# A change to a kernel

A Trainium2 kernel in raw Bass. Each change is traced through the code before it is run; then its result is given, and at the end why.

## The inputs

From the reference program:

~~~python
D_MODEL = 1024
BATCH = 1
SEQ = 256
DEPTH = 1
D_MIX = D_MODEL
D_LRU = D_MIX // 2
D_ATTN = D_MIX - D_LRU
N_LRU_BLOCKS = 8
LRU_BLOCK = D_LRU // N_LRU_BLOCKS
CONV_WIDTH = 4
LRU_C = 8.0
N_HEADS = 8
HEAD_DIM = D_ATTN // N_HEADS
MOBA_BLOCK = 256
MOBA_TOPK = 3
Q_CHUNK = 32
REL_BUCKETS = 32
REL_MAX_DIST = 128
N_GROUPS = 4
EXPERTS_PER_GROUP = 8
N_EXPERTS = N_GROUPS * EXPERTS_PER_GROUP
EXPERT_TOPK = 2
D_EXPERT = 256
MOE_ROWS = 128
LN_EPS = 1e-5
DEEPNORM_ALPHA = (2.0 * DEPTH) ** 0.25
DEEPNORM_BETA = (8.0 * DEPTH) ** -0.25
N_MOD = 6
D_IN_PROJ = 2 * D_LRU + 3 * D_ATTN
DEPTH_2 = 4
N_MIXERS = 3
N_SUB = 3
NORM_EPS = 1e-6
D_FF = 2816
MACARON_W = 0.5
N_A = (DEPTH_2 + 2) // 3
N_B = (DEPTH_2 + 1) // 3
N_C = DEPTH_2 // 3
N_A_VRES = max(N_A - 1, 0)
RW_HEAD = 64
RW_HEADS = D_MODEL // RW_HEAD
RW_DECAY_LORA = max(32, int(round(1.8 * D_MODEL ** 0.5 / 32)) * 32)
RW_AAA_LORA = max(32, int(round(1.8 * D_MODEL ** 0.5 / 32)) * 32)
RW_GN_EPS = 64e-5
MB_GROUPS = 8
def setup_inputs(seed=0):
    out = dict(first_inputs(seed))
    for name, value in second_inputs(seed + 1).items():
        if name != "x":
            out[name + "_2"] = value
    return out
def setup_inputs(seed=0):
    import zlib
    import numpy as np
    out = dict(_drawn_inputs(seed))
    spreads = {}
    factors = {'b_ada': 3.141,
     'conv_b': 7.651,
     'w_gate_a': 2.778,
     'b_gate_a': 8.0,
     'b_gate_x': 8.0,
     'norm_lru_g': 8.0,
     'norm_attn_g': 8.0,
     'b_router_group': 8.0,
     'b_router_expert': 26.595,
     'rw_w1_2': 8.0,
     'rw_w2_2': 8.0,
     'rw_a0_2': 6.151,
     'rw_k_k_2': 3.685,
     'rw_k_a_2': 3.339,
     'rw_ln_w_2': 5.434,
     'rw_ln_b_2': 8.0,
     'rw_v0_2': 64.0,
     'rw_v1_2': 21.52,
     'mb_conv_b_2': 7.457,
     'mb_D_2': 3.614,
     'mb_norm_g_2': 4.056,
     'sw_q_norm_2': 8.0,
     'sw_k_norm_2': 8.0,
     'sw_sinks_2': 64.0,
     'rw_v2_2': 8.0}
    for name, (base, spread) in spreads.items():
        noise = np.random.default_rng([zlib.crc32(name.encode()), seed]).standard_normal(out[name].shape)
        drawn = base * np.exp(spread * noise) if base else spread * noise
        out[name] = jnp.asarray(drawn.astype(out[name].dtype))
    for name, factor in factors.items():
        out[name] = (out[name] * factor).astype(out[name].dtype)
    return out
~~~

## The kernel

This version passes the check below. Parts that the changes do not touch are left out, as marked.

~~~python
from contextlib import ExitStack
import numpy as np
import concourse.bass as bass
from concourse import mybir
P = 128
SEQ = 256
D = 1024
KC = D // P
D_LRU, D_ATTN = 512, 512
HEADS_A, HEAD = 8, 64
REL_BUCKETS, REL_MAX_DIST = 32, 128
N_GROUPS, PER_GROUP = 4, 8
# ... lines 13 to 21 left out
MB_INNER, MB_GROUPS, MB_STATE, MB_HEADS = 2 * D, 8, 128, 32
# ... lines 23 to 96 left out
    place, fill, last = {}, [], {}
# ... lines 98 to 111 left out
    rows, at = [], 0
    for u in range(len(fill)):
        rows.append(None if u in repeated else at)
# ... lines 115 to 179 left out
    place, at = {}, 0
# ... lines 181 to 188 left out
        at, n = place[name]
# ... lines 190 to 214 left out
    at, n = place["router_b"]
# ... lines 216 to 222 left out
    place, at = {}, 0
# ... lines 224 to 231 left out
        at, n = place[name]
# ... lines 233 to 268 left out
        self.sem = nc.semaphore(name).__enter__()
        self.before = 0
        self.made = 0
    def count(self, n):
        self.made += n
        return n
    def at(self, k):
        return self.before + k
# ... lines 277 to 280 left out
        self.rows, _ = stream_rows(place, fill)
# ... lines 282 to 284 left out
        at = nc.sbuf_base
# ... lines 286 to 288 left out
        at = nc.sbuf_base
        self.bufs = sb("bufs", [P, 10, 2048])
# ... lines 291 to 295 left out
        at = nc.sbuf_base
# ... lines 297 to 305 left out
        self.by_token = sb("by_token", [P, 8])
# ... lines 307 to 309 left out
        self.state = sb("state", [P, 2, 512])
        self.narrow = self.state[:, 0, :].rearrange("p (b t) -> p b t", b=2)
        self.psum = nc.alloc_psum_tensor("banks", [P, 8, 512], F32)
# ... lines 313 to 324 left out
        at, n = const_plan()[0][name]
        return self.consts[:, at:at + n]
    def load_const(self, sync, name, dst):
        at, n = const_plan()[0][name]
# ... lines 329 to 332 left out
        at, n = column_plan()[0][name]
        return self.cols[:, at:at + n]
    def event(self, name):
        if name not in self.names:
            self.names[name] = Event(self.nc, name)
        return self.names[name]
# ... lines 339 to 360 left out
        unit, at, n, _ = self.place[key]
# ... lines 362 to 383 left out
    unit, at, n, _ = core.place[key]
# ... lines 385 to 392 left out
    unit, at, n, _ = core.place[key]
# ... lines 394 to 396 left out
def weight_parts(core, b, key, slots, kcs=KC):
    unit, at, n, _ = core.place[key]
# ... lines 399 to 404 left out
def project_split(core, pe, b, key, slots, x, out, done, kcs=KC):
# ... lines 406 to 410 left out
        last = three_products(pe, out, [part[:, k, :] for part in w], [part[:, k, :] for part in x], k == 0, k == kcs - 1)
    core.used(pe, key, last, done)
def project_first_pair(core, pe, keys, slots, x, bank, arrived, done, kcs=KC, per=1):
# ... lines 414 to 430 left out
def chain(core, eng, name):
    s = core.event(f"{name}_step")
    def link(instruction):
        instruction.then_inc(s.sem, s.count(1))
        eng.wait_ge(s.sem, s.made)
        return instruction
    return link
# ... lines 438 to 440 left out
        def _(sync):
            s = core.event("stored")
            sync.dma_start(out.rearrange("(c p) t -> p c t", p=P), core.x[:]).then_inc(s.sem, s.count(16))
            sync.wait_ge(s.sem, s.at(16))
# ... lines 445 to 456 left out
        self.core, self.c_row = core, core.bufs[:, 3, D:2 * D]
# ... lines 458 to 469 left out
        at = 4 * LATER_HALVES[i // 4] + i % 4
# ... lines 471 to 477 left out
        core, part = self.core, slice(at, at + KC)
# ... lines 479 to 483 left out
    rows = [core.bufs[:, 1 + q, :] for q in range(2)]
# ... lines 485 to 512 left out
        def _(act):
            act.wait_ge(c_loaded.sem, c_loaded.at(16))
            act.activation(c_row, c_row, ACT.Silu).then_inc(silu_ready.sem, silu_ready.count(1))
            act.wait_ge(consts_loaded.sem, consts_loaded.at(16))
            act.activation(core.zeros[:].rearrange("p (a t) -> p a t", t=P), core.const("zeros").unsqueeze(1).to_broadcast([P, 4, P]), ACT.Copy)
            center_on_scalar(core, act, cent, squares, centered, squared)
            root_of_tokens(core, act)
            for h in range(HEADS_A):
                act.wait_ge(distances.sem, distances.at(h + 1))
                act.activation(rows[h // 4][:, (h % 4) * 512:(h % 4 + 1) * 512], bank(h), ACT.Copy)\
                    .then_inc(copied.sem, copied.count(1))
        @block.gpsimd
        def _(pool):
            pair_sums(core, pool, squares, squared, core.event("x_paired"), per=2)
# ... lines 527 to 569 left out
def pair_sums(core, pool, squares, squared, paired, per=1, offset=0, pairs=KC // 2):
# ... lines 571 to 574 left out
def token_sums(core, pe, rows, bank, arrived, summed, n=KC, per=1, first=0):
# ... lines 576 to 596 left out
        last = pe.matmul(core.psum[:, bank, 0:SEQ], core.const("ones"), rows[:, c, :], start=(c == 0), stop=(c == KC - 1))
    last.then_inc(summed.sem, summed.count(1))
def spread_tokens(core, pe, column, bank, spread, at=0):
    for t in range(2):
        last = pe.matmul(core.psum[:, bank, at + t * P:at + (t + 1) * P],
                         core.by_token[:, column + t:column + t + 1].to_broadcast([P, P]), core.const("ident"),
                         start=True, stop=True)
# ... lines 604 to 606 left out
        at = t * heads + 2 * c
        last = pe.matmul(core.psum[:, bank, at:at + 2], rows[:, c, t * P:(t + 1) * P], core.const("heads")[:, 0:P:HEAD], start=True, stop=True)
# ... lines 609 to 616 left out
def root_of_tokens(core, act, turn=0, n=2):
# ... lines 618 to 620 left out
def inverse_root_of_tokens(core, dve, bank, count, eps, turn=0, n=2):
# ... lines 622 to 627 left out
    def __init__(self, core, kind, squares, bank, eps=NORM_EPS, turn=0):
        self.core, self.kind, self.squares, self.bank, self.eps, self.turn = core, kind, squares, bank, eps, turn
# ... lines 630 to 635 left out
        core = self.core
# ... lines 637 to 671 left out
def center_stage(core, cent, squares, gain, shift, dst, mean_bank, pre=None, then=None, next_bank=6, before=None, beside=None):
# ... lines 673 to 675 left out
        after = NextNorm(core, then, squares, next_bank, turn=1) if then else None
        center_paired = core.event("center_paired")
        @block.tensor
        def _(pe):
            inverse = core.event("inverse")
            token_sums(core, pe, squares[:, 0:KC:2, :], 4, center_paired, summed, n=KC // 2)
            pe.wait_ge(inverse.sem, inverse.at(1))
            spread_tokens(core, pe, 2, ROOT_BANK, spread)
            if after:
                after.on_tensor(pe)
        @block.scalar
        def _(act):
            center_on_scalar(core, act, cent, squares, centered, squared)
            root_of_tokens(core, act)
            for c in range(KC):
                apply_shift(core, act, dst, cent, shift, c, shifted)
                if c and then == "root":
                    after.square(act, c - 1)
            if then == "root":
                after.square(act, KC - 1)
                root_of_tokens(core, act, turn=1)
        @block.gpsimd
        def _(pool):
            if beside:
                beside(pool)
            pair_sums(core, pool, squares, squared, center_paired, per=2)
            if after:
                after.on_gpsimd(pool)
# ... lines 704 to 724 left out
        def _(pool):
            later.load(pool, LATER_SUMS["output"][0:4])
        @block.tensor
        def _(pe):
            inverse = core.event("inverse")
            token_sums(core, pe, squares, 4, squared, summed, n=n)
            token_sums(core, pe, squares, 6, squared, summed, n=n, first=n)
            pe.wait_ge(inverse.sem, inverse.at(1))
            for q in range(2):
                spread_tokens(core, pe, 2 + 2 * q, ROOT_BANK, spread, at=q * SEQ)
        @block.scalar
        def _(act):
            for c in range(KC):
                act.activation(squares[:, c, :], rows[:, c, :], ACT.Square).then_inc(squared.sem, squared.count(1))
            root_of_tokens(core, act, n=4)
        @block.vector
        def _(dve):
            for number in LATER_SUMS["pair_norm"]:
                later.sum(dve, number)
            dve.wait_ge(summed.sem, summed.at(2))
            inverse_root_of_tokens(core, dve, 4, float(n * P), LN_EPS, n=4)
            dve.wait_ge(spread.sem, spread.at(2))
            for c in range(KC):
                dve.scalar_tensor_tensor(rows[:, c, :], rows[:, c, :], gains[c // n][:, c % n:c % n + 1],
                                         core.psum[:, ROOT_BANK, (c // n) * SEQ:(c // n + 1) * SEQ], ALU.mult, ALU.mult)
    core.end_stage()
def glu_stage(core, key, n, src, residual, ada=None, shift=None, early=0, pre=None, then=None, next_key=None, ahead=None):
    nc = core.nc
    unit0 = core.place[(key, 0)][0]
    work = core.bufs[:, 8, :]
# ... lines 755 to 759 left out
    after = NextNorm(core, then, core.buf(6), 0) if then else None
# ... lines 761 to 798 left out
        def _(sync):
            if ranges:
                sync.dma_start(c_row, core.c_rows[1:2, :].to_broadcast([P, D])).then_inc(c_loaded.sem, c_loaded.count(16))
            core.load_ahead(sync, (key, n - 1))
# ... lines 803 to 957 left out
            def _(pool):
                after.on_gpsimd(pool)
# ... lines 960 to 1087 left out
    core.split_early = len(ahead[0]) if ahead else 0
# ... lines 1089 to 1114 left out
        def _(pool):
            pool.wait_ge(rows_stored.sem, rows_stored.made)
            later.load(pool, LATER_SUMS["recurrence"])
        @block.sync
        def _(sync):
            core.load_ahead(sync, None, SLOTS - 1)
            sync.wait_ge(u_low.sem, u_low.at(KC))
            core.load_ahead(sync, ("gate_x", 0))
# ... lines 1123 to 1200 left out
def lru_stage(core, xc, y_act, out, r, i, a, th, u, bias, later):
    lam, s = core.col("lam"), core.small
    neg, pos, e, t, z, sp, c8, nc8 = (s[:, 4 * k:4 * k + 4] for k in range(8))
    with core.nc.Block() as block:
        gate_sums, sigmoids, small_exp, small_in, rates, decays, roots, root_in = (
# ... lines 1206 to 1209 left out
        def _(sync):
            for t in range(2):
                for h in range(HEADS_A):
                    src = bass.AP(core.scratch.tensor, h * 2 * SEQ + (SEQ - 1) - t * P, [[HEADS_A * 2 * SEQ - 1, P], [1, SEQ]])
                    sync.dma_start(bias[:, h, t, :], src).then_inc(read.sem, read.count(16))
            sync.wait_ge(read.sem, read.at(16 * 16))
        @block.tensor
        def _(pe):
            for g, key in enumerate(("gate_a", "gate_x")):
                w = core.weights(pe, (key, 0)).rearrange("p (c m) -> p c m", c=4)
                for c in range(4):
                    last = pe.matmul(bank(g)[:, c, :], w[:, c, :], xc[:, c, :], start=True, stop=True)
                core.used(pe, (key, 0), last, gate_sums)
# ... lines 1223 to 1261 left out
def attention_stage(core, heads, q, k, v, bias, out, s_buf, p_buf, pt_buf, sinks=None, beside=None):
# ... lines 1263 to 1266 left out
    with core.nc.Block() as block:
        scored, maxed, exped, normed, turned, turned_sb, attended, stored = (
# ... lines 1269 to 1271 left out
            def _(pool):
                beside(pool)
# ... lines 1274 to 1333 left out
        def _(act):
# ... lines 1335 to 1344 left out
            def turned_copy(h):
                act.wait_ge(turned.sem, turned.at(h + 1))
                if h >= 2:
                    act.wait_ge(attended.sem, attended.at(h - 1))
                act.activation(pt_buf(h), bank(1, h), ACT.Copy).then_inc(turned_sb.sem, turned_sb.count(1))
# ... lines 1350 to 1365 left out
    after = NextNorm(core, "mean", None, 6)
# ... lines 1367 to 1372 left out
        def _(pool):
            later.load(pool, LATER_SUMS["output"][4:11])
            later.load(pool, LATER_SUMS["center"])
        @block.sync
        def _(sync):
            core.load_ahead(sync, ("w_out", KC - 1))
        @block.tensor
        def _(pe):
            project_first_pair(core, pe, keys[0:2], w_slots, (high, low), core.psum[:, 0, :], u_low, projected, per=2)
            for b in range(2, KC):
                project_split(core, pe, b, keys[b], w_slots, (high, low), y[:, b, :], projected)
            after.on_tensor(pe)
        @block.scalar
        def _(act):
            for c in range(0, KC, 2):
                act.activation(high[:, c:c + 2, :], merged[:, c:c + 2, :], ACT.Copy).then_inc(u_high.sem, u_high.count(1))
                if c in (0, 2):
                    weight_high(core, act, c // 2, keys[c // 2], w_slots, projected)
            for b in range(2, KC):
                weight_high(core, act, b, keys[b], w_slots, projected)
# ... lines 1393 to 1414 left out
def output_stage(core, key, n, rows, high, low, slots, residual, pre, next_key=None):
    y = core.psum[:, 0:4, :].rearrange("p b (c t) -> p (b c) t", t=SEQ)
    after = NextNorm(core, "root", core.buf(9), 4)
# ... lines 1418 to 1421 left out
    with core.nc.Block() as block:
# ... lines 1423 to 1426 left out
        def _(sync):
            core.load_ahead(sync, keys[-1])
        @block.tensor
        def _(pe):
            project_first_pair(core, pe, keys[0:2], slots, (high, low), core.psum[:, 0, :], u_low, projected, kcs=n, per=2)
            for b in range(2, KC):
                project_split(core, pe, b, keys[b], slots, (high, low), y[:, b, :], projected, kcs=n)
            after.on_tensor(pe)
# ... lines 1435 to 1448 left out
        def _(pool):
            after.on_gpsimd(pool)
        @block.vector
        def _(dve):
# ... lines 1453 to 1462 left out
            for b in range(next_early):
                dve.wait_ge(w_high.sem, w_high.at(KC + b + 1))
                dve.tensor_tensor(w_split[:, b, 1, :], piece(b), w_split[:, b, 0, :].bitcast(F32), ALU.subtract).then_inc(w_low.sem, 1)
# ... lines 1466 to 1471 left out
def moe_stage(core, u, residual, gate):
# ... lines 1473 to 1479 left out
    at = 2 * n
# ... lines 1481 to 1509 left out
    turned = lambda j: core.psum[:, 2 + (j + 1) % 2, 0:SEQ]
# ... lines 1511 to 1513 left out
    after = NextNorm(core, "mean", None, 0)
# ... lines 1515 to 1531 left out
    with nc.Block() as block:
# ... lines 1533 to 1543 left out
        def _(sync):
            core.load_ahead(sync, ("router", 0))
            sync.dma_start(gate_c_row, core.c_rows[0:1, :].to_broadcast([P, D])).then_inc(c_loaded.sem, c_loaded.count(16))
            sync.dma_start(c_row, core.c_rows[1:2, :].to_broadcast([P, D])).then_inc(c_loaded.sem, c_loaded.count(16))
            core.load_ahead(sync, None, unit0 + N_EXPERTS)
            sync.wait_ge(index_ready.sem, index_ready.at(1))
            core.group_base = sync.value_load(core.group_index[0:1, 0:1], min_val=0, max_val=G - 1) * E + core.rows[unit0]
            core.load_ahead(sync, ("moe", units - 1))
        @block.tensor
        def _(pe):
# ... lines 1554 to 1560 left out
            def weight(number, j, b, columns):
# ... lines 1562 to 1677 left out
        def _(act):
# ... lines 1679 to 1685 left out
            def hidden_high(j):
# ... lines 1687 to 1689 left out
                act.activation(h_split[:, j % 2, 0, :], turned(j), ACT.Copy).then_inc(h_high.sem, h_high.count(1))
# ... lines 1691 to 1736 left out
            act.activation(ge, ge, ACT.Exp).then_inc(softened.sem, softened.count(1))
# ... lines 1738 to 1740 left out
            act.activation(ed, ed, ACT.Exp).then_inc(softened.sem, softened.count(1))
# ... lines 1742 to 1774 left out
        def _(pool):
            for i in range(2 * WINDOWS - 2):
                pool.wait_ge(y_scaled.sem, y_scaled.at(i + 1))
                rows = core.x[:, 4 * (i % 2):4 * (i % 2) + 4, :].rearrange("p c t -> p (c t)")
                pool.tensor_tensor(rows, rows, scaled_y, ALU.add).then_inc(x_added.sem, x_added.count(1))
        @block.vector
        def _(dve):
# ... lines 1782 to 1827 left out
            dve.tensor_tensor(ge, lg, bc(gtop, G), ALU.subtract).then_inc(soft_in.sem, soft_in.count(1))
# ... lines 1829 to 1852 left out
            dve.tensor_tensor(ed, m2, m1, ALU.subtract).then_inc(soft_in.sem, soft_in.count(1))
# ... lines 1854 to 1897 left out
def first_block(core, x_in):
# ... lines 1899 to 1908 left out
    bias = core.buf(8, 2).rearrange("p (h a) t -> p h a t", h=HEADS_A)
    lru_stage(core, xc, y_act, lru_out, core.spare[:].rearrange("p (c t) -> p c t", t=SEQ), core.buf(6)[:, 0:4, :], core.buf(6)[:, 4:8, :],
              core.buf(4)[:, 0:4, :], core.buf(4)[:, 4:8, :], bias, later)
    rows = lambda x, h: x[HEAD * (h % 2):HEAD * (h % 2) + HEAD, h // 2, :]
# ... lines 1913 to 1936 left out
    center_stage(core, core.buf(1), core.buf(2), core.gain, sh2, u, 7, before=shift_sums)
    moe_stage(core, u, residual(g2), g2)
    center_stage(core, core.buf(0), core.buf(1), core.col("ln2_g"), core.col("ln2_b"), core.x, 0, first_gain, "root")
def window_projection_stage(core, rows, shift, qk, v_tok, squares, gains):
# ... lines 1941 to 1943 left out
    with core.nc.Block() as block:
# ... lines 1945 to 1947 left out
        heads = 24
# ... lines 1949 to 1957 left out
        def _(sync):
            core.load_ahead(sync, ("sw_v", 0))
            core.load_const(sync, "band", core.bufs[:, 7, D:D + 2 * SEQ])
        @block.tensor
        def _(pe):
# ... lines 1963 to 1983 left out
            for c in range(12):
                spread_by_token(core, pe, spread_bank(c), values, c, heads).then_inc(spread.sem, spread.count(1))
# ... lines 1986 to 2044 left out
    rows = lambda x, c, h: x[HEAD * (h % 2):HEAD * (h % 2) + HEAD, c, :]
# ... lines 2046 to 2055 left out
def rwkv_wide_stage(core, n, h, dx, xs, outs, narrow_inputs, shift):
# ... lines 2057 to 2065 left out
    with core.nc.Block() as block:
# ... lines 2067 to 2074 left out
        def _(sync):
            core.load_ahead(sync, keys[-1])
        @block.gpsimd
        def _(pool):
            for c in range(KC):
                pool.wait_ge(shifted.sem, shifted.at(c + 1))
                pool.tensor_tensor(dx[:, c, 1:], h[:, c, :SEQ - 1], h[:, c, 1:], ALU.subtract)
                pool.tensor_scalar(dx[:, c, 0:1], h[:, c, 0:1], -1.0, None, ALU.mult)\
                    .then_inc(dx_ready.sem, dx_ready.count(1))
# ... lines 2084 to 2158 left out
        def _(dve):
# ... lines 2160 to 2169 left out
            def low_pair(job, q):
                dve.wait_ge(x_high.sem, x_high.at(KC + 4 * (job - 1) + q + 1))
                dve.tensor_tensor(lows[job][:, 2 * q:2 * q + 2, :], xs(job)[:, 2 * q:2 * q + 2, :],
                                  highs[job][:, 2 * q:2 * q + 2, :].bitcast(F32), ALU.subtract).then_inc(x_low.sem, x_low.count(1))
# ... lines 2174 to 2217 left out
        at = RW_HEADS - 2 - 2 * c
        last = pe.matmul(out, slide[:, at:at + RW_HEADS], x[:, c, :], start=(c == 0), stop=(c == KC - 1))
# ... lines 2220 to 2223 left out
        last = pe.matmul(out[base:base + HEAD, c * SEQ:(c + 1) * SEQ],
                         core.const("ident")[0:RW_HEADS, h:h + 1].to_broadcast([RW_HEADS, HEAD]), by_head, start=True, stop=True)
    return last
def rwkv_scale_stage(core, n, h, dx, x_w, x_g, x_a, r, k, v, lw, a, g):
# ... lines 2228 to 2236 left out
    rate = -float(np.exp(-0.5))
# ... lines 2238 to 2241 left out
        sig = {x: core.event(x) for x in names}
# ... lines 2243 to 2250 left out
        def _(sync):
            core.load_ahead(sync, None, core.place[(f"g2{n}", 1)][0] + SLOTS - 1)
            if n == 0:
                sync.wait_ge(sig["v_first_stored"].sem, sig["v_first_stored"].made)
        @block.gpsimd
        def _(pool):
            pool.memset(narrow[32:HEAD, 1, :], 0.0)
            made(pool.memset(narrow[HEAD:P, 1, :], 0.0), "padded")
# ... lines 2259 to 2419 left out
def rwkv_chunk_stage(core, r, k, v, a, b, squares, wides, tails, rest, centering):
# ... lines 2421 to 2432 left out
    state = core.state[:, 0, :].rearrange("p (c m) -> p c m", m=HEAD)
# ... lines 2434 to 2453 left out
    with core.nc.Block() as block:
# ... lines 2455 to 2458 left out
        sig = {x: core.event(x) for x in names}
# ... lines 2460 to 2464 left out
        def _(pe):
# ... lines 2466 to 2487 left out
            def turn_k_and_b(n, g):
                if n:
                    wait(pe, "y_sb", through(n - 1, g))
                    wait(pe, "state_sb", through(n - 1, g))
# ... lines 2492 to 2504 left out
            def products_with_k(n, g, part):
                if part == 0:
                    wait(pe, "turned_sb", through(n, g))
# ... lines 2508 to 2655 left out
        def _(act):
            def copy(out, src, waited, count, signal):
# ... lines 2658 to 2684 left out
            def y_copies(n):
                for g in both:
                    here = lambda x: x[:, 4 * g:4 * g + 4, n * P:(n + 1) * P]
                    y = banks(g)[:, 0, :].rearrange("p (c t) -> p c t", c=4)
                    wait(act, "y_sums", through(n, g))
# ... lines 2690 to 2711 left out
        def _(pool):
            for n in range(2):
                for level in range(1, LEVELS):
                    for g in both:
                        if level == 1:
                            wait(pool, "ab_sb", through(n, g))
                        if n or level > 1:
                            wait(pool, "level_x", level_through(n, g, level) - 2)
                        done(pool.tensor_tensor(masked[g], ab_[g], above[:, level, :].unsqueeze(1).to_broadcast([P, 8, HALF]), ALU.mult),
                             "level_mask")
        @block.vector
        def _(dve):
# ... lines 2724 to 2746 left out
            def k_copies(n, part):
                for g in both:
                    wait(dve, "k_products", 4 * n + 2 * part + g + 1)
                    heads = slice(4 * part, 4 * part + 4)
# ... lines 2751 to 2775 left out
            def states():
                for g in both:
                    wait(dve, "state_sums", g + 1)
# ... lines 2779 to 2783 left out
                for g in both:
                    wait(dve, "state_sb", g + 1)
# ... lines 2786 to 2789 left out
            done(dve.scalar_tensor_tensor(centering, core.const("heads"), -1.0 / HEAD, ident, ALU.mult, ALU.add), "padded")
# ... lines 2791 to 2818 left out
def rwkv_norm_stage(core, n, y, cent, squares, bonus, g, out, loads):
    values = core.small[:, 256:256 + 2 * RW_HEADS]
    pair = lambda x, q: x[:, 2 * q:2 * q + 2, :]
    with core.nc.Block() as block:
# ... lines 2823 to 2827 left out
        def _(sync):
            core.load_ahead(sync, None, loads)
        @block.tensor
        def _(pe):
            for c in range(KC):
                last = sums_by_token(core, pe, squares, c, 5, RW_HEADS)
            last.then_inc(summed.sem, summed.count(1))
            pe.wait_ge(inverse.sem, inverse.at(1))
            for c in range(KC):
                spread_by_token(core, pe, root_bank(c), values, c, RW_HEADS).then_inc(spread.sem, spread.count(1))
        @block.scalar
        def _(act):
            def with_bias(q):
                for c in (2 * q, 2 * q + 1):
                    last = act.activation(bonus[:, c, :], bonus[:, c, :], ACT.Identity, bias=core.col(f"ln_b{n}")[:, c:c + 1])
                last.then_inc(bonus_ready.sem, bonus_ready.count(1))
            with_bias(0)
            act.wait_ge(scaled.sem, scaled.at(1))
            act.activation(values, values, ACT.Sqrt).then_inc(rooted.sem, rooted.count(1))
            for q in range(1, KC // 2):
                with_bias(q)
# ... lines 2849 to 2869 left out
def rwkv(core, i):
# ... lines 2871 to 2878 left out
    rwkv_chunk_stage(core, r, k, v, core.buf(0), a, core.buf(2), idle, [tail[:, q * 2048:(q + 1) * 2048] for q in range(2)],
                     [core.bufs[:, 1, 0:1024], core.bufs[:, 1, 1024:2048], core.spare[:]], core.small[:, 512:512 + P])
# ... lines 2881 to 2883 left out
def mamba_projection_stage(core, rows, shift, z, xbc, raw, dt_raw):
# ... lines 2885 to 2889 left out
    with core.nc.Block() as block:
# ... lines 2891 to 2895 left out
        def _(sync):
            core.load_ahead(sync, ("mb_in", 2 * pairs))
        @block.tensor
        def _(pe):
# ... lines 2900 to 2908 left out
            for part in range(2):
                for k in range(KC):
                    last = pe.matmul(core.psum[0:MB_HEADS, 7, 0:SEQ], w[:, k, :], u[part][:, k, :].bitcast(F32),
# ... lines 2912 to 2914 left out
        def _(act):
# ... lines 2916 to 2918 left out
            def first_taps(q):
                act.wait_ge(evacuated.sem, evacuated.at(z_pairs + q + 1))
                for c in (2 * q, 2 * q + 1):
                    e = act.activation(xbc[:, c, :], raws[q % 3][:, c % 2, 0:SEQ], ACT.Identity,
                                       bias=core.col("mb_conv_b")[:, c:c + 1], scale=core.col("mb_conv_w")[:, c:c + 1])
# ... lines 2924 to 2951 left out
        def _(dve):
            link = chain(core, dve, "dve")
# ... lines 2954 to 2980 left out
                    else:
                        taps(q, 2)
                        taps(q, 3)
            dve.wait_ge(projected.sem, projected.at(2 * pairs + 1))
            dve.tensor_copy(dt_raw, core.psum[0:MB_HEADS, 7, 0:SEQ])
    core.end_stage()
def mamba_prepare_stage(core, x, b, x_tok, b_tok, work, dt_raw, acum, by_token):
    H = MB_HEADS
    rows = lambda q: work[0:H, q * SEQ:(q + 1) * SEQ]
    e, t, s, dt, decay, pos = (rows(q) for q in range(6))
# ... lines 2991 to 2998 stand in the diff
            for n, (src, dst, ck, q) in enumerate(groups):
                if n >= 7:
                    pe.wait_ge(turned_sb.sem, turned_sb.at(n - 6))
# ... lines 3002 to 3009 stand in the diff
        def _(act):
            act.wait_ge(exp_in.sem, exp_in.at(1))
            act.activation(a_neg, core.col("mb_A_log")[0:H, :], ACT.Exp)
            act.activation(e, e, ACT.Exp).then_inc(exped.sem, exped.count(1))
            act.wait_ge(acum_ready.sem, acum_ready.at(1))
            act.activation(decay[:, 0:P], acum[:, 0:P], ACT.Exp, bias=acum[:, P - 1:P], scale=-1.0)\
                .then_inc(decay_ready.sem, decay_ready.count(1))
            for n, (src, dst, ck, q) in enumerate(groups):
                act.wait_ge(turned.sem, turned.at(n + 1))
                act.activation(dst[:, ck, 4 * q * P:4 * (q + 1) * P], core.psum[:, n % 7, :], ACT.Copy)\
                    .then_inc(turned_sb.sem, turned_sb.count(1))
        @block.vector
        def _(dve):
            link = chain(core, dve, "dve")
            link(dve.tensor_scalar(dt_raw, dt_raw, core.col("mb_dt_bias")[0:H, :], None, ALU.add))
            link(dve.tensor_scalar(pos, dt_raw, 0.0, None, ALU.max))
            dve.scalar_tensor_tensor(e, dt_raw, -1.0, dt_raw, ALU.mult, ALU.min).then_inc(exp_in.sem, exp_in.count(1))
            dve.wait_ge(exped.sem, exped.at(1))
            log1p_series(dve, link, dt, e, t, s)
            link(dve.tensor_tensor(dt, dt, pos, ALU.add))
            link(dve.tensor_scalar(t, dt, a_neg, -1.0, ALU.mult, ALU.mult))
            for ck in range(2):
# ... lines 3032 to 3048 stand in the diff
    upto = core.const("causal")[:, P:2 * P]
    values = core.small[:, 256:256 + 2 * MB_GROUPS]
    with core.nc.Block() as block:
        gated, squared, summed, scaled, rooted, inverse, spread = (
# ... lines 3053 to 3059 stand in the diff
        def _(pe):
            def pairs_and_rows(g):
                if g:
                    pe.wait_ge(sig["cb_sb"].sem, sig["cb_sb"].at(g))
                for a in range(2):
                    now = slice(a * P, (a + 1) * P)
# ... lines 3066 to 3072 stand in the diff
                                     start=True, stop=True)
                last.then_inc(sig["row_sums"].sem, sig["row_sums"].count(1))
            def square_sums(g):
                pe.wait_ge(squared.sem, squared.at(g + 1))
                for t in range(2):
                    for c in (2 * g, 2 * g + 1):
                        last = pe.matmul(core.psum[:, 5, t * MB_GROUPS + g:t * MB_GROUPS + g + 1], z[:, c, t * P:(t + 1) * P],
                                         core.const("ones")[:, 0:1], start=(c == 2 * g), stop=(c == 2 * g + 1))
                return last
            def state_sums(g):
                pe.wait_ge(sig["xw_sb"].sem, sig["xw_sb"].at(g + 1))
                if g:
                    pe.wait_ge(sig["state_sb"].sem, sig["state_sb"].at(g))
                pe.matmul(core.psum[:, 3, 0:4 * HEAD], b_tok[:, 0, g * P:(g + 1) * P], xw, start=True, stop=True)\
                    .then_inc(sig["state_sums"].sem, sig["state_sums"].count(1))
            pairs_and_rows(0)
            state_sums(0)
            pairs_and_rows(1)
# ... lines 3091 to 3096 stand in the diff
                if g:
                    pe.wait_ge(sig["y_sb"].sem, sig["y_sb"].at(g))
                for h in range(4):
                    base = HEAD * (h % 2)
# ... lines 3101 to 3107 stand in the diff
                if g + 2 < MB_GROUPS:
                    pairs_and_rows(g + 2)
                if g:
                    square_sums(g - 1)
            square_sums(MB_GROUPS - 1).then_inc(summed.sem, summed.count(1))
            pe.wait_ge(inverse.sem, inverse.at(1))
            for g in range(MB_GROUPS):
                for t in range(2):
                    at = t * MB_GROUPS + g
                    last = pe.matmul(spread_bank(g)[:, t * P:(t + 1) * P], values[:, at:at + 1].to_broadcast([P, P]), core.const("ident"),
                                     start=True, stop=True)
                last.then_inc(spread.sem, spread.count(1))
        @block.scalar
        def _(act):
            def square(g):
# ... lines 3123 to 3135 stand in the diff
                    act.wait_ge(sig["y_sums"].sem, sig["y_sums"].at(g))
                act.activation(state, core.psum[:, 3, 0:4 * HEAD], ACT.Copy)\
                    .then_inc(sig["state_sb"].sem, sig["state_sb"].count(1))
            decays(0)
            row_exps(0)
            state_copy(0)
            for g in range(MB_GROUPS):
                if g + 1 < MB_GROUPS:
                    decays(g + 1)
                    row_exps(g + 1)
                    state_copy(g + 1)
# ... lines 3147 to 3174 stand in the diff
            def row_parts(g):
# ... lines 3176 to 3199 stand in the diff
                    last = dve.scalar_tensor_tensor(x[:, 2 * g + c, :], x[:, 2 * g + c, :], core.col("mb_D")[:, 2 * g + c:2 * g + c + 1],
                                                    y[:, c, :], ALU.mult, ALU.add)
                last.then_inc(sig["y_sb"].sem, sig["y_sb"].count(1))
# ... lines 3203 to 3210 stand in the diff
            dve.wait_ge(rooted.sem, rooted.at(1))
            dve.reciprocal(values, values).then_inc(inverse.sem, inverse.count(1))
            for c in range(2 * MB_GROUPS):
# ... lines 3214 to 3217 left out
def mamba(core, i):
    u, z, x = core.buf(0), core.buf(1, 2), core.buf(3, 2)
    xbc = core.buf(3, 4)
    b, c_ = core.buf(5), core.buf(6)
    x_tok = core.bufs[:, 7:9, :]
    b_tok = core.bufs[:, 0:1, 0:1024]
    dt_raw, acum = core.state[0:MB_HEADS, 0, 0:SEQ], core.state[0:MB_HEADS, 0, SEQ:2 * SEQ]
    by_token, state = core.state[:, 1, 0:5 * MB_HEADS], core.state[:, 1, 5 * MB_HEADS:5 * MB_HEADS + 4 * HEAD]
    mamba_projection_stage(core, u, core.mod[:, 3 * KC:4 * KC], z, xbc, core.bufs[:, 9, :], dt_raw)
    mamba_prepare_stage(core, x, b, x_tok, b_tok, core.bufs[:, 9, :], dt_raw, acum, by_token)
    mamba_scan_stage(core, x, z, b, c_, x_tok, b_tok, acum, by_token, core.bufs[:, 9, :], core.bufs[:, 0, 1024:2048],
                     core.spare[:, 0:512], state)
    output_stage(core, "mb_out", MB_INNER // P, x, core.split_buf(0, 2), core.split_buf(3, 2),
                 [core.bufs_split[:, q, :] for q in (5, 6, 7)], gated_residual(core), last_gain(core, i))
EARLY_RANGES = 4
def adaln_gain(core, dve, link, i, sub):
    scale = core.mod[:, (3 * sub + 1) * KC:(3 * sub + 2) * KC]
    g = core.col(f"norm_g{i}")[:, sub * KC:(sub + 1) * KC]
    if sub < 2:
        made = (slice(0, EARLY_RANGES * KC), slice(EARLY_RANGES * KC, 9 * KC))[sub]
# ... lines 3238 to 3241 left out
def layer_ffn(core, i, s, early, next_key=None, ahead=None):
    sub = 2 * s
    shift, gate = (core.mod[:, (3 * sub + v) * KC:(3 * sub + v + 1) * KC] for v in (0, 2))
    last = i + 1 == DEPTH_2 and s == 1
# ... lines 3246 to 3256 left out
    layer_ffn(core, i, 0, early=2 if i else 0, ahead=([(first, 0), (first, 1)], core.weight_slots(8)[0:2]))
    (rwkv, mamba, window_attention)[i % 3](core, i)
    layer_ffn(core, i, 1, early=0 if i % 3 == 1 else 3, next_key=f"ffn{i + 1}0" if i + 1 < DEPTH_2 else None)
def build(nc, place, fill, parts, stream, ada, c_rows, cols, consts, rel_bias, x_in, out):
    core = Core(nc, stream, cols, consts, place, fill)
    core.rel_bias, core.ada = rel_bias, ada
    core.c_rows = c_rows
    core.scratch = nc.dram_tensor("bias_rows", (P, HEADS_A, 2 * SEQ), F32, kind="Internal").ap()
    core.v_first = nc.dram_tensor("v_first", (P, KC, SEQ), F32, kind="Internal").ap()
# ... lines 3266 to 3276 left out
    rows, count = stream_rows(place, fill)
    stream = np.zeros((count, P, UNIT), np.float32)
    weights = weight_arrays(inp)
    for key, (unit, at, n, _) in place.items():
# ... lines 3281 to 3298 left out
~~~

## The check

Each version is built for the chip and then run in the instruction-level simulator with its race detector on. The run must end, and the outputs must be finite and agree with the reference within bounds. A version can fail by a data race, a semaphore race, a deadlock, NaN or inf, wrong values, a read of memory that it has not written, or a refusal by the build. The simulator fills memory that was never written with NaN and refuses most reads of bytes that still belong to an earlier tile. The race detector takes semaphore waits and drains, with what follows from them, as order. Queue order serves between TensorE's matmuls and transposes, except in the row-tile case below; on another engine it does not order a compute instruction's write after an earlier compute instruction's read, whatever the distance. It also counts as data races, when nothing orders them, two engines on one PSUM bank and 32-partition quadrant, reads included; two matmuls from different row tiles of one tiling mode into one bank and quadrant; and two Pool instructions in which different Q7 cores both read or both write the same 16 partitions, the cores being counted from each operand's start partition. A wait on an engine's compute instruction covers its earlier compute instructions. Most reads of SBUF or PSUM bytes last written under another tensor's name are refused, padding included.

## Change 1, to the kernel above

~~~diff
--- before.py
+++ after.py
@@ -2991,8 +2991,8 @@
     a_neg = core.small[0:H, 0:1]
     ident = core.const("ident")
     with core.nc.Block() as block:
-        exp_in, exped, rate, acum_ready, decay_ready, dt_tokens, turned, turned_sb, dt_weight = (core.event(q) for q in (
-            "exp_in", "exped", "rate", "acum_ready", "decay_ready", "dt_tokens", "turned", "turned_sb", "dt_weight"))
+        exp_in, exped, rate, acum_ready, decay_ready, dt_tokens, turned, turned_sb = (core.event(q) for q in (
+            "exp_in", "exped", "rate", "acum_ready", "decay_ready", "dt_tokens", "turned", "turned_sb"))
         groups = [(x, x_tok, ck, q) for ck in range(2) for q in range(4)] + [(b, b_tok, 0, q) for q in range(2)]
         @block.tensor
         def _(pe):
@@ -3002,8 +3002,8 @@
                 for c in range(4):
                     last = pe.transpose(core.psum[:, n % 7, c * P:(c + 1) * P], src[:, 4 * q + c, ck * P:(ck + 1) * P], ident)
                 last.then_inc(turned.sem, turned.count(1))
-            pe.wait_ge(dt_weight.sem, dt_weight.at(1))
-            for n, (src, ck) in enumerate(((dt, 0), (dt, 1), (acum, 0), (acum, 1), (pos, 0))):
+            pe.wait_ge(decay_ready.sem, decay_ready.at(1))
+            for n, (src, ck) in enumerate(((dt, 0), (dt, 1), (acum, 0), (acum, 1), (decay, 0))):
                 last = pe.transpose(core.psum[:, 7, n * H:(n + 1) * H], src[:, ck * P:(ck + 1) * P], ident[0:H, 0:H])
             last.then_inc(dt_tokens.sem, dt_tokens.count(1))
         @block.scalar
@@ -3032,17 +3032,16 @@
                 last = dve.tensor_tensor_scan(acum[:, ck * P:(ck + 1) * P], core.const("ones")[0:H, :], t[:, ck * P:(ck + 1) * P],
                                               0.0, ALU.mult, ALU.add)
             last.then_inc(acum_ready.sem, acum_ready.count(1))
-            dve.wait_ge(decay_ready.sem, decay_ready.at(1))
-            dve.tensor_tensor(pos[:, 0:P], dt[:, 0:P], decay[:, 0:P], ALU.mult).then_inc(dt_weight.sem, dt_weight.count(1))
             dve.wait_ge(dt_tokens.sem, dt_tokens.at(1))
-            dve.tensor_copy(by_token, core.psum[:, 7, 0:5 * H])
+            dve.tensor_copy(by_token[:, 0:2 * H], core.psum[:, 7, 0:2 * H])
+            dve.tensor_scalar(by_token[:, 2 * H:4 * H], core.psum[:, 7, 2 * H:4 * H], -1.0, None, ALU.mult)
+            dve.tensor_copy(by_token[:, 4 * H:5 * H], core.psum[:, 7, 4 * H:5 * H])
     core.end_stage()
 def mamba_scan_stage(core, x, z, b, c_, x_tok, b_tok, acum, by_token, part, decay, row_part, state):
     H = MB_HEADS
-    dt, ac = (by_token[:, q * 2 * H:(q + 1) * 2 * H].rearrange("p (a h) -> p a h", a=2) for q in range(2))
+    dt, minus_ac = (by_token[:, q * 2 * H:(q + 1) * 2 * H].rearrange("p (a h) -> p a h", a=2) for q in range(2))
     weight = by_token[:, 4 * H:5 * H]
-    m = part[:, 0:1024].rearrange("p (h a t) -> p h a t", h=4, a=2)
-    d = decay.rearrange("p (h a t) -> p h a t", h=4, a=2)
+    m = [q.rearrange("p (h a t) -> p h a t", h=4, a=2) for q in (part[:, 0:1024], decay)]
     cs = [q.rearrange("p (h t) -> p h t", h=4) for q in (part[:, 1024:1536], row_part)]
     cb = part[:, 1536:1792].rearrange("p (a t) -> p a t", a=2)
     xw = part[:, 1792:2048]
@@ -3053,7 +3052,7 @@
             core.event(s) for s in ("evacuated", "squared", "square_sum", "scaled", "rooted", "inverse", "spread"))
         def spread_bank(g):
             return core.psum[:, (6, 7, 1, 2)[g // 2], (g % 2) * SEQ:(g % 2 + 1) * SEQ]
-        names = ("cb_sums", "cb_sb", "row_sums", "diffs", "decays", "rows_exp", "cs_sb", "xw_sb", "state_sums", "state_sb", "m_sb", "y_sums", "y_sb")
+        names = ("cb_sums", "cb_sb", "row_sums", "decays", "rows_exp", "cs_sb", "xw_sb", "x_dt", "state_sums", "state_sb", "m_sb", "y_sums", "y_sb")
         sig = {q: core.event(q) for q in names}
         rows = [core.psum[:, at:at + 2, :].rearrange("p b (h a t) -> p (b h) a t", h=2, a=2) for at in (1, 6)]
         @block.tensor
@@ -3066,7 +3065,6 @@
                     last = pe.matmul(core.psum[:, 0, now], b[:, g, now], c_[:, g, now], start=True, stop=True)
                 last.then_inc(sig["cb_sums"].sem, sig["cb_sums"].count(1))
                 if g >= 2:
-                    pe.wait_ge(sig["diffs"].sem, sig["diffs"].at(g - 1))
                     pe.wait_ge(sig["rows_exp"].sem, sig["rows_exp"].at(g - 1))
                 for h in range(4):
                     last = pe.matmul(rows[g % 2][:, h, :, :], core.const("ident")[0:H, 4 * g + h:4 * g + h + 1].to_broadcast([H, P]), acum,
@@ -3091,6 +3089,7 @@
             for g in range(MB_GROUPS):
                 if g + 1 < MB_GROUPS:
                     state_sums(g + 1)
+                pe.wait_ge(sig["x_dt"].sem, sig["x_dt"].at(g + 1))
                 pe.wait_ge(sig["m_sb"].sem, sig["m_sb"].at(g + 1))
                 pe.wait_ge(sig["cs_sb"].sem, sig["cs_sb"].at(g + 1))
                 pe.wait_ge(sig["state_sb"].sem, sig["state_sb"].at(g + 1))
@@ -3101,7 +3100,7 @@
                     xh = lambda a: x_tok[:, a, (4 * g + h) * HEAD:(4 * g + h + 1) * HEAD]
                     for a in range(2):
                         out = core.psum[base:base + HEAD, 4, (h // 2) * SEQ + a * P:(h // 2) * SEQ + (a + 1) * P]
-                        last = pe.matmul(out, xh(a), m[:, h, a, :], start=True, stop=(a == 0))
+                        last = pe.matmul(out, xh(a), m[g % 2][:, h, a, :], start=True, stop=(a == 0))
                         if a:
                             last = pe.matmul(out, state[:, h * HEAD:(h + 1) * HEAD], cs[g % 2][:, h, :], start=False, stop=True)
                 last.then_inc(sig["y_sums"].sem, sig["y_sums"].count(1))
@@ -3123,13 +3122,16 @@
                 act.wait_ge(gated.sem, gated.at(g + 1))
                 act.activation(z[:, 2 * g:2 * g + 2, :], x[:, 2 * g:2 * g + 2, :], ACT.Square).then_inc(squared.sem, squared.count(1))
             def row_exps(g):
-                act.wait_ge(sig["diffs"].sem, sig["diffs"].at(g + 1))
+                act.activation(cs[g % 2], rows[g % 2][:, :, 1, :], ACT.Exp).then_inc(sig["rows_exp"].sem, sig["rows_exp"].count(1))
+            def decays(g):
+                act.wait_ge(sig["row_sums"].sem, sig["row_sums"].at(g + 1))
                 if g >= 2:
                     act.wait_ge(sig["y_sums"].sem, sig["y_sums"].at(g - 1))
-                act.activation(cs[g % 2], rows[g % 2][:, :, 1, :], ACT.Exp).then_inc(sig["rows_exp"].sem, sig["rows_exp"].count(1))
-            def decays(g):
-                act.wait_ge(sig["diffs"].sem, sig["diffs"].at(g + 1))
-                act.activation(d, d, ACT.Exp).then_inc(sig["decays"].sem, sig["decays"].count(1))
+                for h in range(4):
+                    for a in range(2):
+                        last = act.activation(m[g % 2][:, h, a, :], rows[g % 2][:, h, a, :], ACT.Exp,
+                                              bias=minus_ac[:, a, 4 * g + h:4 * g + h + 1])
+                last.then_inc(sig["decays"].sem, sig["decays"].count(1))
             def state_copy(g):
                 act.wait_ge(sig["state_sums"].sem, sig["state_sums"].at(g + 1))
                 if g:
@@ -3147,28 +3149,25 @@
                 square(g)
             act.wait_ge(scaled.sem, scaled.at(1))
             act.activation(values, values, ACT.Sqrt).then_inc(rooted.sem, rooted.count(1))
+        @block.gpsimd
+        def _(pool):
+            for g in range(MB_GROUPS):
+                heads = slice(4 * g, 4 * g + 4)
+                x_heads = x_tok[:, :, 4 * g * HEAD:(4 * g + 4) * HEAD].rearrange("p a (h m) -> p a h m", m=HEAD)
+                pool.tensor_tensor(x_heads, x_heads, dt[:, :, heads].unsqueeze(3).to_broadcast([P, 2, 4, HEAD]), ALU.mult)\
+                    .then_inc(sig["x_dt"].sem, sig["x_dt"].count(1))
+                pool.wait_ge(sig["x_dt"].sem, sig["x_dt"].at(g + 1))
+                if g:
+                    pool.wait_ge(sig["state_sums"].sem, sig["state_sums"].at(g))
+                pool.tensor_tensor(xw.rearrange("p (h m) -> p h m", m=HEAD), x_heads[:, 0, :, :],
+                                   weight[:, heads].unsqueeze(2).to_broadcast([P, 4, HEAD]), ALU.mult)\
+                    .then_inc(sig["xw_sb"].sem, sig["xw_sb"].count(1))
         @block.vector
         def _(dve):
-            link = chain(core, dve, "dve")
-            def weigh(g):
-                if g:
-                    dve.wait_ge(sig["state_sums"].sem, sig["state_sums"].at(g))
-                for h in range(4):
-                    head = 4 * g + h
-                    last = dve.tensor_scalar(xw[:, h * HEAD:(h + 1) * HEAD], x_tok[:, 0, head * HEAD:(head + 1) * HEAD],
-                                             weight[:, head:head + 1], None, ALU.mult)
-                last.then_inc(sig["xw_sb"].sem, sig["xw_sb"].count(1))
-            def diffs(g):
-                dve.wait_ge(sig["row_sums"].sem, sig["row_sums"].at(g + 1))
+            def pairs_kept(g):
+                dve.wait_ge(sig["cb_sums"].sem, sig["cb_sums"].at(g + 1))
                 if g:
                     dve.wait_ge(sig["m_sb"].sem, sig["m_sb"].at(g))
-                for h in range(4):
-                    for a in range(2):
-                        last = dve.tensor_scalar(d[:, h, a, :], rows[g % 2][:, h, a, :], ac[:, a, 4 * g + h:4 * g + h + 1], 0.0,
-                                                 ALU.subtract, ALU.min)
-                last.then_inc(sig["diffs"].sem, sig["diffs"].count(1))
-            def pairs_kept(g):
-                dve.wait_ge(sig["cb_sums"].sem, sig["cb_sums"].at(g + 1))
                 dve.tensor_tensor(cb, core.psum[:, 0, 0:SEQ].rearrange("p (a t) -> p a t", a=2),
                                                   upto.unsqueeze(1).to_broadcast([P, 2, P]), ALU.mult)\
                     .then_inc(sig["cb_sb"].sem, sig["cb_sb"].count(1))
@@ -3176,24 +3175,19 @@
                 dve.wait_ge(sig["rows_exp"].sem, sig["rows_exp"].at(g + 1))
                 dve.tensor_tensor(cs[g % 2], cs[g % 2], c_[:, g, P:SEQ].unsqueeze(1).to_broadcast([P, 4, P]), ALU.mult)\
                     .then_inc(sig["cs_sb"].sem, sig["cs_sb"].count(1))
-            weigh(0)
-            diffs(0)
+            def kept_decays(g):
+                dve.wait_ge(sig["decays"].sem, sig["decays"].at(g + 1))
+                dve.wait_ge(sig["cb_sb"].sem, sig["cb_sb"].at(g + 1))
+                dve.scalar_tensor_tensor(m[g % 2], m[g % 2], 1.0, cb.unsqueeze(1).to_broadcast([P, 4, 2, P]), ALU.min, ALU.mult)\
+                    .then_inc(sig["m_sb"].sem, sig["m_sb"].count(1))
             pairs_kept(0)
-            weigh(1)
+            kept_decays(0)
             row_parts(0)
             for g in range(MB_GROUPS):
-                dve.wait_ge(sig["decays"].sem, sig["decays"].at(g + 1))
-                dve.wait_ge(sig["cb_sb"].sem, sig["cb_sb"].at(g + 1))
-                for h in range(4):
-                    for a in range(2):
-                        last = dve.scalar_tensor_tensor(m[:, h, a, :], d[:, h, a, :], dt[:, a, 4 * g + h:4 * g + h + 1], cb[:, a, :],
-                                                        ALU.mult, ALU.mult)
-                last.then_inc(sig["m_sb"].sem, sig["m_sb"].count(1))
                 if g + 1 < MB_GROUPS:
-                    diffs(g + 1)
                     pairs_kept(g + 1)
-                if g + 2 < MB_GROUPS:
-                    weigh(g + 2)
+                    kept_decays(g + 1)
+                    row_parts(g + 1)
                 dve.wait_ge(sig["y_sums"].sem, sig["y_sums"].at(g + 1))
                 y = core.psum[:, 4, :].rearrange("p (c t) -> p c t", c=2)
                 for c in range(2):
@@ -3203,8 +3197,6 @@
                 dve.wait_ge(sig["y_sb"].sem, sig["y_sb"].at(g + 1))
                 dve.tensor_tensor(x[:, 2 * g:2 * g + 2, :], x[:, 2 * g:2 * g + 2, :], z[:, 2 * g:2 * g + 2, :], ALU.mult)\
                     .then_inc(gated.sem, gated.count(1))
-                if g + 1 < MB_GROUPS:
-                    row_parts(g + 1)
             dve.wait_ge(summed.sem, summed.at(1))
             dve.tensor_scalar(values, core.psum[:, 5, 0:2 * MB_GROUPS], 1.0 / (2 * P), NORM_EPS, ALU.mult, ALU.add)\
                 .then_inc(scaled.sem, scaled.count(1))
~~~

### Trace

1. Hunks in order.
 - Prepare, names: event `dt_weight` goes.
 - Prepare, PE: waits `decay_ready`; the fifth transpose into bank 7 takes `decay` in place of `pos`.
 - Prepare, DVE: the product `dt*decay` and its waits go. `by_token` is filled by three instructions, with columns 64:128 negated.
 - Scan, views: `ac` becomes `minus_ac`; `m` becomes two buffers, `part[:, 0:1024]` and `decay`.
 - Scan, names: `diffs` goes, `x_dt` arrives.
 - Scan, PE: the `diffs` wait goes, an `x_dt` wait is added, and `m[g % 2]` is read.
 - Scan, ACT: `decays` reads PSUM rows with a bias and writes `m[g % 2]`; `row_exps` loses its waits.
 - Scan, Pool: a new block scales `x_tok` in place and makes `xw`.
 - Scan, DVE: `weigh` and `diffs` go, `kept_decays` arrives, `row_parts(g+1)` moves earlier.

2. Prepare ordering. Does the PE still wait for `dt` and `acum`? `decay_ready` comes from ACT after `act.wait_ge(acum_ready.sem, acum_ready.at(1))`. `acum_ready` is on the second scan, and a wait covers DVE's earlier instructions, among them the linked `dt` add. All three sources are therefore ordered. Only `decay[:, 0:P]` is read, because the new tuple has `(decay, 0)`, and ACT writes exactly `decay[:, 0:P]`.

3. Prepare, bank 7. Groups use `n % 7`, banks 0 to 6, so bank 7 has only the five transposes, at columns 0:160. DVE reads after `dt_tokens`. The three outputs are 0:64, 64:128 and 128:160, disjoint and together `5 * H`. The last three carry no increment; the next reader is beyond `core.end_stage()`, whose body is left out, where the single old copy also had no increment.

4. Arithmetic. The old pair matrix was exp(min(row - ac, 0)) * dt * cb, applied to x. The new one is min(exp(row + minus_ac), 1) * cb, applied to x*dt, which is the same in exact arithmetic. The old `xw` was x*(dt*decay); the new one is (x*dt)*decay for chunk 0, as `x_heads[:, 0, :, :]` and `weight[:, heads]` give. The D term uses channel-major `x`, not `x_tok`, so the in-place scaling does not reach it. `(4 * g + h) * HEAD` selects the same columns as the Pool slice: g=0 0:256, g=3 768:1024, g=7 1792:2048.

5. Pool operands. For g=0, `x_heads` is [P, 2, 4, 64] and `dt[:, :, heads]` is [P, 2, 4], broadcast by step 0. That is three free dimensions per operand; everything is in SBUF and starts at partition 0. Each Q7 core keeps its own 16 partitions. The second instruction reads what the first wrote, after `pool.wait_ge(sig["x_dt"].sem, sig["x_dt"].at(g + 1))`. The PSUM ban on GpSimd is respected.

6. Reuse of `xw`. Pool g=1 waits `state_sums.at(1)`, meaning that the PE has consumed `xw` of g=0; g=4 waits 4; g=7 waits 7. PE `state_sums(g)` waits `xw_sb.at(g+1)`. Can Pool g=4 write `x_tok` while the PE still reads g=3 or earlier? The columns are disjoint (1024:1280 against 768:1024). The PE's own wait `x_dt.at(g + 1)` orders the y matmuls after scaling.

7. ACT writes of `m`. `decays(0)` waits `row_sums.at(1)`; `decays(2)` waits `row_sums.at(3)` and `y_sums.at(1)`. The latter means the PE has read `m[0]` of g=0, and since the PE waited `m_sb.at(1)`, DVE's in-place pass is done too. `decays(5)` waits `y_sums.at(4)`, the group 3 products; `decays(7)` waits 6, group 5. Same parity, correct distance.

8. Does `row_exps` without waits race? `decays(g)` always precedes it on ACT, and its waits on `row_sums` and `y_sums` stand earlier in the same stream. They cover both the row bank and `cs[g % 2]`, whose last users, `row_parts(g-2)` and the PE, precede `y_sums`.

9. PSUM rows. PE `pairs_and_rows(2)` waits `rows_exp.at(1)`. `row_exps(0)` follows `decays(0)` on ACT, and the wait covers earlier ACT instructions, so both readers of banks 1 and 2 are done. DVE no longer reads the rows in these banks, so dropping `diffs` leaves no unordered reader of them. Odd groups use banks 6 and 7. The final `spread_bank` writes follow `inverse`, which needs all squares, after the last ACT row reads.

10. DVE. `pairs_kept(1)` overwrites `cb`, read by `kept_decays(0)`; `m_sb.at(1)` is waited first. `kept_decays(1)` waits `decays.at(2)` and `cb_sb.at(2)` before touching `m[1]`. Its `cb.unsqueeze(1)` broadcast has three free dimensions and all operands are SBUF. `row_parts(1)` writes `cs[1]` after `rows_exp.at(2)`. The removed `link` has no use in the printed tail; the end of that loop is left out.

11. Deadlock, first trips. PE: pairs 0, then `state_sums(0)` on `xw_sb.at(1)` from Pool, then pairs 1 on `cb_sb.at(1)`. ACT: `decays(0)`, `row_exps(0)`, `state_copy(0)`, then `decays(1)`, `row_exps(1)`, and `state_copy(1)` on `state_sums.at(2)` and `y_sums.at(1)`. DVE passes `kept_decays(1)` and `row_parts(1)`, then waits `y_sums.at(1)`. PE g=0: `state_sums(1)` needs `xw_sb.at(2)`; Pool g=1 needs `state_sums.at(1)`, already made. The y matmuls need `m_sb.at(1)` and `cs_sb.at(1)`, both made. Then pairs 2 needs `cb_sb.at(2)` and `rows_exp.at(1)`, both made. ACT's `square(0)` needs `gated.at(1)`, which DVE makes after `y_sums.at(1)`.

12. Middle and last trips. At g=3 DVE first needs `cb_sums.at(5)`, from PE trip 2, and `decays.at(5)`, from ACT trip 3. ACT reached trip 3 after `square(2)` on `gated.at(3)`, from DVE trip 2. Before PE trip 3 ends, `cb_sb.at(6)` is wanted for pairs 5; DVE makes it in trip 4, `pairs_kept(5)`, after `y_sums.at(4)`, which PE trip 3 increments before that wait. At g=7 no new work is asked for, and `square_sums(7)` waits `squared.at(8)`. No cycle appears.

13. Correction to step 11: pairs 2 follows y of g=0 and needs `cb_sb.at(2)`, made by `pairs_kept(1)` before DVE waits for y. The order stands.

14. Overflow. `acum` falls with time, so for entries above the diagonal row + minus_ac is positive, up to the chunk's total decay. The old code clamped before Exp; the new one clamps after. A total over about 88 makes Exp +inf in `m`. Then `ALU.min` with 1.0 gives 1 and the masked finite `cb` gives 0. No NaN can form, since row and bias are finite and the inf never meets a 0 before the min. The ranges of `mb_A_log` and the time steps are not printed, so an inf in `m` is possible. The stated requirement is finite outputs; whether the simulator objects to a passing inf is not printed.

15. New names and memory. `m[1]` is `bufs[:, 0, 1024:2048]`, formerly the difference buffer; `b_tok` uses 0:1024 of it. ACT writes each half in full (eight pieces of 128) before any read. `minus_ac` columns were written in prepare. Nothing is read unwritten.

16. Weighing. Ordering, banks, shapes and arithmetic close. The riskiest access is ACT's write of `m[g % 2]`, closed by `act.wait_ge(sig["y_sums"].sem, sig["y_sums"].at(g - 1))`. The remaining risk is an intermediate inf from the unclamped Exp, which the minimum removes before any product. The forecast is a pass, with E as the main alternative.

Verdict before the run: it passes the check (chance of passing: 69 in 100).

### Result

The version produced NaN or inf.

~~~text
NonfiniteError: dt.float32@banks_set+1280:[[4096, 128], [1, 128]]_acted has 1796 nonfinite elements, 10.9619140625%
~~~

## Trying a fix

Step 14 found this fault but judged the inf harmless. Offset 1280 in `banks` is bank 2, column 256: `h=3`, `a=0` of an even group. Of that Exp's 128 by 128 results, 1796 (10.96%) are nonfinite. The clamp must precede Exp, on ACT.

~~~diff
--- before.py
+++ after.py
@@ -3034,11 +3034,9 @@
             last.then_inc(acum_ready.sem, acum_ready.count(1))
             dve.wait_ge(dt_tokens.sem, dt_tokens.at(1))
-            dve.tensor_copy(by_token[:, 0:2 * H], core.psum[:, 7, 0:2 * H])
-            dve.tensor_scalar(by_token[:, 2 * H:4 * H], core.psum[:, 7, 2 * H:4 * H], -1.0, None, ALU.mult)
-            dve.tensor_copy(by_token[:, 4 * H:5 * H], core.psum[:, 7, 4 * H:5 * H])
+            dve.tensor_copy(by_token, core.psum[:, 7, 0:5 * H])
     core.end_stage()
 def mamba_scan_stage(core, x, z, b, c_, x_tok, b_tok, acum, by_token, part, decay, row_part, state):
     H = MB_HEADS
-    dt, minus_ac = (by_token[:, q * 2 * H:(q + 1) * 2 * H].rearrange("p (a h) -> p a h", a=2) for q in range(2))
+    dt, ac = (by_token[:, q * 2 * H:(q + 1) * 2 * H].rearrange("p (a h) -> p a h", a=2) for q in range(2))
     weight = by_token[:, 4 * H:5 * H]
     m = [q.rearrange("p (h a t) -> p h a t", h=4, a=2) for q in (part[:, 0:1024], decay)]
@@ -3053,5 +3051,5 @@
         def spread_bank(g):
             return core.psum[:, (6, 7, 1, 2)[g // 2], (g % 2) * SEQ:(g % 2 + 1) * SEQ]
-        names = ("cb_sums", "cb_sb", "row_sums", "decays", "rows_exp", "cs_sb", "xw_sb", "x_dt", "state_sums", "state_sb", "m_sb", "y_sums", "y_sb")
+        names = ("cb_sums", "cb_sb", "row_sums", "diffs", "decays", "rows_exp", "cs_sb", "xw_sb", "x_dt", "state_sums", "state_sb", "m_sb", "y_sums", "y_sb")
         sig = {q: core.event(q) for q in names}
         rows = [core.psum[:, at:at + 2, :].rearrange("p b (h a t) -> p (b h) a t", h=2, a=2) for at in (1, 6)]
@@ -3130,7 +3128,9 @@
                 for h in range(4):
                     for a in range(2):
-                        last = act.activation(m[g % 2][:, h, a, :], rows[g % 2][:, h, a, :], ACT.Exp,
-                                              bias=minus_ac[:, a, 4 * g + h:4 * g + h + 1])
-                last.then_inc(sig["decays"].sem, sig["decays"].count(1))
+                        last = act.activation(m[g % 2][:, h, a, :], rows[g % 2][:, h, a, :], ACT.Relu,
+                                              bias=ac[:, a, 4 * g + h:4 * g + h + 1], scale=-1.0)
+                last.then_inc(sig["diffs"].sem, sig["diffs"].count(1))
+                act.wait_ge(sig["diffs"].sem, sig["diffs"].at(g + 1))
+                act.activation(m[g % 2], m[g % 2], ACT.Exp, scale=-1.0).then_inc(sig["decays"].sem, sig["decays"].count(1))
             def state_copy(g):
                 act.wait_ge(sig["state_sums"].sem, sig["state_sums"].at(g + 1))
~~~

Relu of `ac - row` is never negative, so Exp with `scale=-1.0` stays within 0 and 1. ACT waits for `diffs` before reading `m` back; that semaphore depends only on earlier ACT work, so no cycle arises. Reads of the row banks still precede `rows_exp`. The buffers stay the same and one event returns. The main risk is a later fault that the inf hid, since the scan never ran to its end. Chance of passing: 85 in 100.

The patched version passed the check.

The pass confirms that bounding the exponent before Exp ends the failure; the patched version was not run on a chip. The patch cures the overflow. It gives up the negated columns and the eight Exps of a group straight from PSUM, for eight Relus, a wait and one Exp over `m[g % 2]`, all still on ACT. The clamp did not have to be on ACT: the original kernel made it on DVE. `ALU.min` with 1.0 is now redundant. The other printed Exps over `acum` have arguments of at most 0.

## Why change 1 failed

The deciding rule is the check's "NaN or inf", which the message applies to an activation's own result and not only to an output. `ALU.min` with 1.0 comes only in the later `kept_decays`.

The original kernel clamped first: `ALU.subtract, ALU.min` with 0.0 in `diffs`, ahead of Exp.

On a chip, not run, +inf or a large saturated value would likely become 1 at the min and then be masked, so likely only the checker objects.

The trace in hindsight. Step 14's "the inf never meets a 0 before the min" was taken as enough, and "whether the simulator objects to a passing inf is not printed". The check lists "NaN or inf" as a failure of its own, beside the demand for finite outputs, so a passing inf could already count; step 16's appeal to the later minimum therefore does not close it.

The deleted clamp ahead of `act.activation(d, d, ACT.Exp)` showed that positive exponents were expected. Their size depends on inputs whose values are not printed, so certainty was unavailable, but the risk deserved more than second place. Step 4's equality is sound in exact arithmetic but says nothing about range.

Step 14's "above the diagonal" fits only a matrix with t down the rows; in `m` as stored, with s on partitions, the overflowing t < s entries lie below the diagonal.

Step 12 miscounts one wait: pairs 5 waits `cb_sb.at(5)`, not 6, and `pairs_kept(4)` makes it in DVE trip 3, before that trip's wait on `y_sums`. A wait on 6 would have been a cycle, since `pairs_kept(5)` itself needs pairs 5. Its finding of no deadlock stands, and the patched version ran to its end.

To carry over. When a change moves a clamp from before an Exp to after it, bound the Exp's argument over every element computed, masked ones included. A later min or mask does not help where the check rejects inf on the way.
